# A change to a kernel

A Trainium2 kernel in raw Bass. Each change is traced through the code before it is run; then its result is given, and at the end why.

## The reference

~~~python
import math
import jax, jax.numpy as jnp
from jax import lax
import numpy as np
D_MODEL = 2048
BATCH = 1
SEQ = 256
DEPTH = 1
DEC_BATCH = 8
DEC_SEQ = 1
PAST_LEN = 2048
PAGE_SIZE = 128
GLA_HEADS = 4
GLA_DK = (D_MODEL // 2) // GLA_HEADS
GLA_DV = D_MODEL // GLA_HEADS
GLA_RANK = 16
GLA_TAU = 16
GLA_CHUNK = 64
CONV_DIM = D_MODEL
CONV_WIDTH = 3
PEER_HEADS = 8
N_KEYS = 128
N_EXPERTS = N_KEYS * N_KEYS
PEER_TOPK = 16
DQ_HALF = 128
PEER_BLOCK = 128
EPS = 1e-6
W_IN_WIDTHS = (GLA_HEADS * GLA_DK, GLA_HEADS * GLA_DK, GLA_HEADS * GLA_DV, GLA_HEADS * GLA_DV,
               GLA_RANK, CONV_DIM, CONV_DIM, CONV_DIM, D_MODEL, D_MODEL)
D_IN = sum(W_IN_WIDTHS)
kernel_name = "gla_shortconv_peer_hybrid_step"
def rmsnorm(x, g):
    xf = x.astype(jnp.float32)
    xf = xf * lax.rsqrt(jnp.mean(xf * xf, axis=-1, keepdims=True) + EPS)
    return (xf * g.astype(jnp.float32)).astype(x.dtype)
def gla_chunked(q, k, v, loga, s0):
    B, L, H, DK = q.shape
    DV = v.shape[-1]
    C = math.gcd(L, GLA_CHUNK)
    n = L // C
    def to_chunks(t):
        return t.astype(jnp.float32).reshape(B, n, C, H, t.shape[-1]).transpose(1, 0, 3, 2, 4)
    qs, ks, vs, gs = to_chunks(q), to_chunks(k), to_chunks(v), to_chunks(loga)
    causal = jnp.tril(jnp.ones((C, C), dtype=bool))
    def step(S, inp):
        qc, kc, vc, gc = inp
        b = jnp.cumsum(gc, axis=2)
        diff = b[:, :, :, None, :] - b[:, :, None, :, :]
        decay = jnp.exp(jnp.where(causal[None, None, :, :, None], diff, -jnp.inf))
        attn = jnp.einsum('bhid,bhjd,bhijd->bhij', qc, kc, decay)
        o = (jnp.einsum('bhij,bhjv->bhiv', attn, vc)
             + jnp.einsum('bhid,bhdv->bhiv', qc * jnp.exp(b), S))
        bl = b[:, :, -1:, :]
        S_new = (jnp.exp(bl[:, :, 0, :])[..., None] * S
                 + jnp.einsum('bhjd,bhjv->bhdv', kc * jnp.exp(bl - b), vc))
        return S_new, o
    S_fin, o = lax.scan(step, s0.astype(jnp.float32), (qs, ks, vs, gs))
    o = o.transpose(1, 0, 3, 2, 4).reshape(B, L, H, DV)
    return o.astype(q.dtype), S_fin.astype(s0.dtype)
def peer(h, w_query, sub_keys, expert_u, expert_v):
    B, L, D = h.shape
    T = B * L
    ht = h.reshape(T, D)
    q = (ht @ w_query).reshape(T, PEER_HEADS, 2, DQ_HALF)
    s1 = jnp.einsum('thd,nd->thn', q[:, :, 0], sub_keys[0]).astype(jnp.float32)
    s2 = jnp.einsum('thd,nd->thn', q[:, :, 1], sub_keys[1]).astype(jnp.float32)
    v1, i1 = lax.top_k(s1, PEER_TOPK)
    v2, i2 = lax.top_k(s2, PEER_TOPK)
    cand = (v1[..., :, None] + v2[..., None, :]).reshape(T, PEER_HEADS, PEER_TOPK * PEER_TOPK)
    cidx = (i1[..., :, None] * N_KEYS + i2[..., None, :]).reshape(T, PEER_HEADS, PEER_TOPK * PEER_TOPK)
    top, pos = lax.top_k(cand, PEER_TOPK)
    idx = jnp.take_along_axis(cidx, pos, axis=-1)
    g = jax.nn.softmax(top, axis=-1).astype(h.dtype)
    blk = math.gcd(T, PEER_BLOCK)
    nb = T // blk
    def one_block(args):
        xb, ib, gb = args
        u = jnp.take(expert_u, ib, axis=0)
        a = jnp.einsum('thkd,td->thk', u, xb)
        w = gb * jax.nn.gelu(a, approximate=False)
        vg = jnp.take(expert_v, ib, axis=0)
        return jnp.einsum('thk,thkd->td', w, vg)
    out = lax.map(one_block, (ht.reshape(nb, blk, D),
                              idx.reshape(nb, blk, PEER_HEADS, PEER_TOPK),
                              g.reshape(nb, blk, PEER_HEADS, PEER_TOPK)))
    return out.reshape(B, L, D)
def layer(x, s_gla, s_conv, norm1_g, w_in, w_alpha_up, b_alpha, gla_norm_g, conv_w, conv_b,
          w_out, norm2_g, w_query, sub_keys, expert_u, expert_v):
    B, L, _ = x.shape
    h = rmsnorm(x, norm1_g)
    p = h @ w_in
    points = []
    acc = 0
    for w in W_IN_WIDTHS[:-1]:
        acc += w
        points.append(acc)
    q, k, v, r, alr, cb, cc, cx, ga, gb = jnp.split(p, points, axis=-1)
    loga = jax.nn.log_sigmoid((alr @ w_alpha_up + b_alpha).astype(jnp.float32)) / GLA_TAU
    q = q.reshape(B, L, GLA_HEADS, GLA_DK) * (GLA_DK ** -0.5)
    k = k.reshape(B, L, GLA_HEADS, GLA_DK)
    v = v.reshape(B, L, GLA_HEADS, GLA_DV)
    loga = loga.reshape(B, L, GLA_HEADS, GLA_DK)
    o, s_gla_new = gla_chunked(q, k, v, loga, s_gla)
    o = rmsnorm(o, gla_norm_g.reshape(GLA_HEADS, GLA_DV))
    y_a = jax.nn.silu(r) * o.reshape(B, L, GLA_HEADS * GLA_DV)
    u = cc * cx
    buf = jnp.concatenate([s_conv.astype(u.dtype), u], axis=1)
    z = conv_b
    for j in range(CONV_WIDTH):
        z = z + buf[:, j:j + L] * conv_w[j]
    y_b = cb * z
    s_conv_new = buf[:, L:]
    m = jax.nn.sigmoid(ga) * y_a + jax.nn.sigmoid(gb) * y_b
    x = x + m @ w_out
    x = x + peer(rmsnorm(x, norm2_g), w_query, sub_keys, expert_u, expert_v)
    return x, s_gla_new, s_conv_new.astype(s_conv.dtype)
def setup_inputs(seed: int = 0) -> dict:
    key = jax.random.key(seed)
    ks = jax.random.split(key, 20)
    nrm = jax.random.normal
    f32 = jnp.float32
    return {
        "x_prompt": nrm(ks[0], (BATCH, SEQ, D_MODEL), f32),
        "x_sample": nrm(ks[1], (DEC_BATCH, DEC_SEQ, D_MODEL), f32),
        "state_gla": 0.5 * nrm(ks[2], (DEPTH, DEC_BATCH, GLA_HEADS, GLA_DK, GLA_DV), f32),
        "state_conv": nrm(ks[3], (DEPTH, DEC_BATCH, CONV_WIDTH - 1, CONV_DIM), f32),
        "norm1_g": 1.0 + 0.02 * nrm(ks[4], (DEPTH, D_MODEL), f32),
        "w_in": nrm(ks[5], (DEPTH, D_MODEL, D_IN), f32) * D_MODEL ** -0.5,
        "w_alpha_up": nrm(ks[6], (DEPTH, GLA_RANK, GLA_HEADS * GLA_DK), f32) * GLA_RANK ** -0.5,
        "b_alpha": 1.0 + 0.1 * nrm(ks[7], (DEPTH, GLA_HEADS * GLA_DK), f32),
        "gla_norm_g": 1.0 + 0.02 * nrm(ks[8], (DEPTH, GLA_HEADS * GLA_DV), f32),
        "conv_w": nrm(ks[9], (DEPTH, CONV_WIDTH, CONV_DIM), f32) * CONV_WIDTH ** -0.5,
        "conv_b": 0.02 * nrm(ks[10], (DEPTH, CONV_DIM), f32),
        "w_out": nrm(ks[11], (DEPTH, D_MODEL, D_MODEL), f32) * D_MODEL ** -0.5,
        "norm2_g": 1.0 + 0.02 * nrm(ks[12], (DEPTH, D_MODEL), f32),
        "w_query": nrm(ks[13], (DEPTH, D_MODEL, PEER_HEADS * 2 * DQ_HALF), f32) * D_MODEL ** -0.5,
        "sub_keys": nrm(ks[14], (DEPTH, 2, N_KEYS, DQ_HALF), f32) * DQ_HALF ** -0.5,
        "expert_u": nrm(ks[15], (DEPTH, N_EXPERTS, D_MODEL), f32) * D_MODEL ** -0.5,
        "expert_v": 0.1 * nrm(ks[16], (DEPTH, N_EXPERTS, D_MODEL), f32),
        "norm_f_g": 1.0 + 0.02 * nrm(ks[17], (D_MODEL,), f32),
    }
def reference(x_prompt, x_sample, state_gla, state_conv, norm1_g, w_in, w_alpha_up, b_alpha,
              gla_norm_g, conv_w, conv_b, w_out, norm2_g, w_query, sub_keys, expert_u, expert_v,
              norm_f_g):
    xp, xs = x_prompt, x_sample
    zero_gla = jnp.zeros((BATCH, GLA_HEADS, GLA_DK, GLA_DV), state_gla.dtype)
    zero_conv = jnp.zeros((BATCH, CONV_WIDTH - 1, CONV_DIM), state_conv.dtype)
    gla_p, conv_p, gla_s, conv_s = [], [], [], []
    for l in range(DEPTH):
        wts = (norm1_g[l], w_in[l], w_alpha_up[l], b_alpha[l], gla_norm_g[l], conv_w[l], conv_b[l],
               w_out[l], norm2_g[l], w_query[l], sub_keys[l], expert_u[l], expert_v[l])
        xp, sg, sc = layer(xp, zero_gla, zero_conv, *wts)
        gla_p.append(sg)
        conv_p.append(sc)
        xs, sg, sc = layer(xs, state_gla[l], state_conv[l], *wts)
        gla_s.append(sg)
        conv_s.append(sc)
    y_prompt = rmsnorm(xp, norm_f_g)
    y_sample = rmsnorm(xs, norm_f_g)
    return (y_prompt, y_sample, jnp.stack(gla_p), jnp.stack(conv_p), jnp.stack(gla_s), jnp.stack(conv_s))
_drawn_inputs = setup_inputs
def setup_inputs(seed=0):
    import zlib
    import numpy as np
    out = dict(_drawn_inputs(seed))
    spreads = {}
    factors = {'gla_norm_g': 8.0, 'conv_b': 5.646, 'norm2_g': 8.0, 'norm_f_g': 2.823}
    for name, (base, spread) in spreads.items():
        noise = np.random.default_rng([zlib.crc32(name.encode()), seed]).standard_normal(out[name].shape)
        drawn = base * np.exp(spread * noise) if base else spread * noise
        out[name] = __import__('jax').numpy.asarray(drawn.astype(out[name].dtype))
    for name, factor in factors.items():
        out[name] = (out[name] * factor).astype(out[name].dtype)
    return out
~~~

## The kernel

This version passes the check below. Parts that the changes do not touch are left out, as marked.

~~~python
from contextlib import ExitStack
import concourse.bass as bass
# ... lines 3 to 8 stand in the diff
AX_X = mybir.AxisListType.X
P = 128
EPS = 1e-6
CHUNK = 128
# ... lines 13 to 15 left out
def hybrid_step(nc, x_prompt, x_sample, state_gla, state_conv, norm1_g, w_in, w_alpha_up, b_alpha,
                gla_norm_g, conv_w, conv_b, w_out, norm2_g, w_query, sub_keys, expert_u, expert_v,
                norm_f_g, y_prompt, y_sample, gla_prompt, conv_prompt, gla_sample, conv_sample):
    D = x_prompt.shape[2]
    TP, TS = x_prompt.shape[1], x_sample.shape[0]
    T = TP + TS
    KT = D // P
    H, DK, DV = state_gla.shape[2:]
    KD = DK // P
# ... lines 25 to 27 left out
    PH, TOPK = 8, 16
# ... lines 29 to 38 left out
    B_OUT = B_SIX + H * SIX_PER_HEAD
    B_QRY = B_OUT + KT
    B_END = B_QRY + 2 * PH
    N_PAR = 6
    WARM = (16, 16, 4)
    STRIP = 32
# ... lines 45 to 62 left out
    with ExitStack() as ctx:
        top = (nc.sbuf_base + 63) // 64 * 64
        where = [top]
        def sb_at(name, shape, dt, at):
            return nc.alloc_sbuf_tensor_at(name, shape, dt, offset=at)
        def room(nbytes):
            at = where[0]
# ... lines 70 to 77 stand in the diff
        def sb(name, shape, dt=F32):
            return sb_at(name, shape, dt, room(size(shape)))
        def sem(name):
            return ctx.enter_context(nc.semaphore(name))
        ident = sb("ident", [P, P])
        at_causal = where[0]
# ... lines 84 to 94 left out
        rstd = sb("rstd", [P, 3])
# ... lines 96 to 102 left out
        where[0] = (where[0] + 255) // 256 * 256
# ... lines 104 to 106 left out
        at_raw = where[0]
        raw = [sb(f"raw{s}", [P, KT, P]) for s in range(4)]
        at_w = where[0]
        w_hi = [sb(f"w_hi{s}", [P, KT, P], F32R) for s in range(2)]
        w_lo = [sb(f"w_lo{s}", [P, KT, P], F32R) for s in range(2)]
        at_qk = room(4 * KT * T)
# ... lines 113 to 116 left out
        at_tok = room(4 * 3 * D)
# ... lines 118 to 120 left out
        x2_tok = sb_at("x2_tok", [P, 3, D], F32, at_act)
        at_head = where[0]
# ... lines 123 to 138 left out
        N_S = 8
# ... lines 140 to 162 left out
        alr = sb_at("alr", [P, T], F32, at_gate + size([P, HV, T]))
        stage = [sb_at(f"stage{s}", [P, T], F32, at_head + 1056 * s) for s in range(2)]
        bank = [ctx.enter_context(nc.psum_tensor(f"bank{b}", [P, 512], F32)) for b in range(8)]
        ACC, MISC, OB, KV0, KV1, OS = 0, 2, 3, 4, 5, 6
        N_BLK, N_SUM = 2 * PH, 9
        xn_tok = sb_at("xn_tok", [P, 3, D], F32, at_qk)
        assert at_qk + size([P, 3, D]) + size([P, P]) <= at_tok
# ... lines 170 to 178 stand in the diff
        val = sb("val", [P, 2, TOPK])
        key_u = sb("key_u", [P, 2, TOPK], U32)
        key_f = sb("key_f", [P, 2, TOPK])
        best = sb("best", [P, TOPK])
        pos = sb("pos", [P, TOPK], U32)
        pos_u = sb("pos_u", [P, 2, TOPK], U32)
# ... lines 185 to 204 left out
        g_all = sb("g_all", [P, N_BLK * TOPK])
        w_all = sb("w_all", [P, N_BLK * TOPK])
        idx_s = sb("idx_s", [P, PH], U32)
        g_s = sb("g_s", [P, PH])
        w_s = sb("w_s", [P, PH])
        x2_junk = sb_at("x2_junk", [P, 512], F32, where[0])
        weigher = [sb(f"weigher{s}", [P, TOPK, STRIP]) for s in range(2)]
# ... lines 212 to 220 stand in the diff
        two = 2 * size([P, D])
        wq_at = (at_qk + size([P, D]), at_raw + two, at_raw, at_w, at_qk + size([P, D]), at_raw + two, at_raw,
# ... lines 223 to 253 stand in the diff
        QUERIES = {1: (3, 4), 2: (5, 6), 3: (7,)}
        LEFT, RIGHT = (slice(3 * 512 + x * 256, 3 * 512 + (x + 1) * 256) for x in range(2))
        TILE_0, SAMPLES = [(0, j) for j in range(4)], [(2, 0)]
        Y_ORDER = SAMPLES + TILE_0 + [(1, j) for j in range(4)]
        TOTAL, TURNED, SCORED, SMALL, PICKED = 7, 0, 1, 2, (6, 4)
        def sum_bank(t, j):
            return (4 + j, j, 6)[t]
        def table_bank(g):
            return 5 + g % 2
# ... lines 263 to 268 left out
        def spread_over(first, last, total, b, s):
            slots = TOPK * (last[0] - first[0]) + last[1] - first[1]
            at = TOPK * (b - first[0]) + s - first[1]
            return range(0) if not 0 <= at < slots else range(at * total // slots, (at + 1) * total // slots)
        def quarters_at(b, s):
            return spread_over((DENSE_U[0], 0), (DENSE_U[1], 0), N_QUARTER, b, s)
        def parts_at(b, s):
            return spread_over((TABLE[0], 4), (TABLE[1], 0), N_GRP * GROUP // PART, b, s)
        def step_at(b, s):
            return TOPK * (b - DENSE_V) + s if 0 <= TOPK * (b - DENSE_V) + s < N_STEP else None
# ... lines 279 to 287 stand in the diff
                    order_of.append((V_, g - 1, s, "pe"))
                if g == S_U and s % 2:
                    order_of.append((US_, 0, s // 2, "dot"))
                if g == S_V and s % 2:
                    order_of.append((VS_, 0, s // 2, "pe"))
        for n, (kind, g, s, who) in enumerate(order_of):
# ... lines 294 to 307 stand in the diff
        for g in range(1, N_BLK + 1):
            z_order.append(("w", g - 1))
            if g + 1 < N_BLK:
                z_order.append(("idx", g + 1))
        def nth_z(kind, b):
            return z_order.index((kind, b))
# ... lines 314 to 327 left out
        mm_done = sem("mm_done")
# ... lines 329 to 369 left out
        s_in = [sem(f"s_in{s}") for s in range(N_S)]
        s_out = [sem(f"s_out{s}") for s in range(N_S)]
# ... lines 372 to 387 left out
            return 2 * nth + 1 + ("scores", "powers").index(what)
        retrieved = sem("retrieved")
        row_in = sem("row_in")
# ... lines 391 to 397 stand in the diff
        wq_in = [sem(f"wq_in{h}") for h in range(PH)]
        xs_raw = sem("xs_raw")
        xs_put = sem("xs_put")
# ... lines 401 to 410 left out
        sc_mm = sem("sc_mm")
# ... lines 412 to 422 left out
        pick_step = sem("pick_step")
# ... lines 424 to 467 left out
        def _(sp):
# ... lines 469 to 486 left out
            sp.dma_start(krow[:], sub_keys.rearrange("o s n d -> n (o s) d")).then_inc(keys_conv_in, 16)
# ... lines 488 to 492 left out
            def load_blocks(c):
                for g_ in range(2):
                    for q in range(4):
                        sp.dma_start(xq[c % 2][32 * q:32 * q + 32, g_], x_blocks[q, 2 * c + g_]).then_inc(xq_in[c % 2], 16)
            def store_turned(c):
                sp.wait_ge(xq_done, c + 1)
                sp.dma_start(x_turned[:, :, 64 * c:64 * (c + 1)], xt[c % 2][:].rearrange("p k g t -> p k (g t)")).then_inc(xt_out[c % 2], 16)
            for n0 in range(4, B_SIX):
                load(n0, win[:, :, (n0 - 1) * P:n0 * P])
                if n0 == 6:
                    sp.wait_ge(rs_done, 1)
# ... lines 504 to 514 left out
            for j in range(KT):
                if j == 4:
                    sp.wait_ge(mm_done, B_OUT + 1)
                load(B_OUT + j, wout[:, :, j * P:(j + 1) * P])
            sp.wait_ge(cleared, 1)
            sp.dma_start(g_row[:], norm2_g.partition_broadcast(P).rearrange("p o d -> p (o d)")).then_inc(row_in, 16)
            sp.wait_ge(al_done, 2 * KT)
            sp.wait_ge(mm_done, B_OUT + 1)
            def load_query(h):
                sp.dma_start(wq[h][:], wqry[:, :, 2 * h * P:2 * (h + 1) * P]).then_inc(wq_in[h], 16)
            load_query(0)
            sp.wait_ge(lo_done, B_QRY - 1)
            load_query(1)
            sp.wait_ge(lo_done, B_QRY)
            load_query(2)
            sp.wait_ge(mm_done, B_QRY)
            load_query(3)
            for h, older in ((4, 0), (5, 1), (6, 2), (7, 4)):
                sp.wait_ge(mm_done, B_QRY + 2 * older + 2)
                load_query(h)
            def load_shared(table, a, slot):
# ... lines 536 to 543 stand in the diff
                sp.wait_ge(du_tr, 4 * (a - 1))
                load_shared(eu, a, a % 2)
            sp.wait_ge(du_mm, N_QUARTER)
            for a in range(N_SHARED):
                if a >= N_DN:
                    sp.wait_ge(dv_mm, 4 * ((a - N_DN) // 2 + 1))
                elif a >= 2:
                    sp.wait_ge(t_mm, N_GRP * GROUP // PART)
                load_shared(ev, a, a % N_DN)
            sp.wait_ge(conv_copy, 16)
            yp = y_prompt.rearrange("b l d -> (b l) d")
            ys = y_sample.rearrange("b s d -> (b s) d")
            for nth, (t, j) in enumerate(Y_ORDER):
                sp.wait_ge(y_ready, nth + 1 if nth < N_SUM - 1 else N_SUM + 2)
                rows = TS if t == 2 else STRIP
                for c in range(4 if nth < N_SUM - 1 else 2):
                    row0 = 0 if t == 2 else t * P + j * STRIP
                    out = (ys if t == 2 else yp)[row0:row0 + rows, c * 512:(c + 1) * 512]
                    sp.dma_start(out, y_out_at[c * STRIP:c * STRIP + rows, t, j * 512:(j + 1) * 512]).then_inc(y_out, 16)
            sp.wait_ge(y_out, 16 * 4 * N_SUM)
        @block.gpsimd
        def _(pool):
# ... lines 566 to 613 left out
            for part, t in ((2, 0), (2, 1), (3, 0)):
                cols_ = slice(part * 512, (part + 1) * 512)
# ... lines 616 to 624 left out
            def load_s(n):
                j, k = s_pair(n % M)
                g.dma_start(s_ring[n % N_S][:], st_in[:, n // M, k, j, :]).then_inc(s_in[n % N_S], 16)
# ... lines 628 to 637 left out
            for step in range(H * M):
                j, k = s_pair(step % M)
                pool.wait_ge(s_new, ONE + step + 1)
                g.dma_start(st_out[:, step // M, k, j, :], s_ring[step % N_S][:]).then_inc(s_out[step % N_S], 16)
                if k == 1 and step // 8 + 1 < 2 * H:
                    load_v(step // 8 + 1, step % 4)
                if step >= 4 and step + 4 < H * M:
                    old = step - 4
                    pool.wait_ge(s_out[old % N_S], 16 * (old // N_S + 1))
                    pool.wait_ge(os_mm, ONE + old // 4 + 1)
                    load_s(old + N_S)
            for s in range(N_S):
                pool.wait_ge(s_out[s], 16 * (H * M // N_S))
# ... lines 651 to 661 left out
            made(g.iota(iota_key[:], pattern=[[1, P]], base=0, channel_multiplier=0,
                        allow_small_or_imprecise_dtypes=True))
            assert n == N_CONSTS + N_LATE_CONSTS, n
            def free_slot(n):
# ... lines 666 to 671 stand in the diff
                        pool.wait_ge(u_used, count)
                    else:
                        pool.wait_ge(pe_used, count)
            def fetch(table, kind, g_, s, idx):
                n = turn_of[kind, g_, s]
                free_slot(n)
                last = LAST_PICKED if kind in (U_, V_) else NKEY * NKEY - 1
                g.indirect_dma_start(ring[slot_of[n]][:], None, table, bass.IndirectOffsetOnAxis(ap=idx, axis=0),
                                     bounds_check=last, oob_is_err=False).then_inc(ring_in[slot_of[n]], 16)
            for b in range(N_BLK + 1):
                if b < N_BLK:
                    pool.wait_ge(retrieved, b + 2 if b else 1)
                if b == S_U:
                    pool.wait_ge(s_step, S_PICKED)
                for s in range(TOPK):
                    if b == 0 and s == 8:
                        pool.wait_ge(retrieved, 2)
# ... lines 689 to 699 left out
        def _(act):
            a = nc.scalar
            def hi(n0, i=0, L=0):
# ... lines 703 to 707 left out
                a.activation(w_hi[n0 % 2][:], raw[s][:], ACT.Copy).then_inc(hi_done, 1)
# ... lines 709 to 711 left out
            for r, rows in ((80, norm1_g), (80 + KT, norm2_g), (80 + 2 * KT, b_alpha), (0, gla_norm_g),
                            (KT, conv_w.rearrange("o j c -> (o j) c")), (4 * KT, conv_b)):
                rows = rows.rearrange("j (r c) -> (j r) c", c=P)
                act.dma_start(prow[r:r + rows.shape[0], :], rows).then_inc(par_in, 16)
# ... lines 716 to 726 left out
            for t in range(2):
                cols_ = slice(512, 1024)
# ... lines 729 to 965 left out
            def turned_out(i):
# ... lines 967 to 969 left out
                a.activation(uT[i % 4][:], bank[TURNED][:].rearrange("p (z e) -> p z e", z=4), ACT.Copy).then_inc(du_copied, 1)
            def scored_out(m):
                act.wait_ge(du_mm, 4 * m + 4)
# ... lines 973 to 980 stand in the diff
                        blk = slice((b - 1) * TOPK, b * TOPK)
                        act.wait_ge(u_used, eaten(U_, b - 1, TOPK - 1))
                        a.activation(w_all[:, blk], w_all[:, blk], ACT.Gelu).then_inc(gelu_done, 1)
                        if b == S_U + 1:
                            act.wait_ge(u_used, eaten(US_, 0, PH - 1))
                            a.activation(w_s[:], w_s[:], ACT.Gelu).then_inc(ws_step, 1)
                            act.wait_ge(ws_step, WS_READY)
                            for x in range(PH):
                                a.activation(diag_s[x][:], gather8[:], ACT.Copy, scale=w_s[:, x:x + 1]).then_inc(ws_step, 1)
# ... lines 990 to 992 left out
                        if b == DENSE_U[1]:
                            act.wait_ge(du_mm, N_QUARTER)
                            for j in range(4):
                                act.wait_ge(pe_used, eaten(V_, PH - 1, 4 * j + 3))
                                a.activation(y0_sb[:, j, :], bank[sum_bank(0, j)][:], ACT.Copy).then_inc(y0_ready, 1)
# ... lines 998 to 1003 left out
                    if b == 6 and 4 <= s < 8:
                        j = s - 4
                        act.wait_ge(rep_mm, j + 1)
                        a.activation(xs_rep[:, j * 512:(j + 1) * 512], bank[SMALL][:], ACT.Copy).then_inc(rep_ready, 1)
# ... lines 1008 to 1014 left out
                    if b == ROWS_LAST and s == 12:
                        act.wait_ge(rst_step, RST_SPREAD)
                        a.activation(rst_row[:], bank[0][:, 0:TP], ACT.Copy).then_inc(rst_step, 1)
# ... lines 1018 to 1029 left out
            a.activation(y_out_at[:, 1, RIGHT], y_out_at[:, 1, RIGHT], ACT.Copy, scale=y_rs[:, N_SUM - 1:N_SUM]).then_inc(y_ready, 1)
# ... lines 1031 to 1035 left out
        def _(dve):
            v = nc.vector
            count = [0]
# ... lines 1039 to 1046 left out
            def norm():
# ... lines 1048 to 1068 left out
                cols_ = slice(0, 512)
# ... lines 1070 to 1073 left out
                cols_ = slice(3 * 512, 4 * 512)
# ... lines 1075 to 1286 left out
            def chained(ins):
                links[0] += 1
                ins.then_inc(chain, 1)
                dve.wait_ge(chain, links[0])
# ... lines 1291 to 1328 left out
            def pick(r, rows):
                shape = [rows, TOPK, TOPK]
# ... lines 1331 to 1348 left out
            def first_experts():
                shape = [P, TS, TOPK]
# ... lines 1351 to 1391 left out
            def experts_of(b):
                blk = slice(b * TOPK, (b + 1) * TOPK)
                pick(every, P)
                v.scalar_tensor_tensor(out=idx_all[:, blk], in0=key_sel[:, 0, :], scalar=float(NKEY),
                                       in1=key_sel[:, 1, :], op0=ALU.mult, op1=ALU.add).then_inc(retrieved, 1)
# ... lines 1397 to 1400 left out
            def dot(b, s):
                k = ring_slot(U_, b, s)
                dve.wait_ge(ring_in[k], landed(U_, b, s))
                v.tensor_tensor_reduce(ring[k][:], ring[k][:], xn_tok[:, b // PH, :], taken[:, b % 2, s:s + 1], 0.0, ALU.mult,
                                       ALU.add, w_all[:, b * TOPK + s:b * TOPK + s + 1]).then_inc(u_used, 1)
            def dot_s(s):
# ... lines 1407 to 1409 left out
                dve.wait_ge(ring_in[k], landed(US_, 0, s))
                v.tensor_tensor_reduce(ring[k][:], ring[k][:], xs_rep[:], 1.0, 0.0, ALU.mult, ALU.add,
                                       w_s[:, s:s + 1]).then_inc(u_used, 1)
            def widen(kind, b, src):
                n = nth_z(kind, b)
                v.tensor_tensor(widened[n % 2][:], src.unsqueeze(1).broadcast_to([P, TS, TOPK]),
                                mod8[:].unsqueeze(2).broadcast_to([P, TS, TOPK]), ALU.mult).then_inc(widened_ready, 1)
# ... lines 1417 to 1421 left out
            def turned_idx(b):
                n = nth_z("idx", b)
                dve.wait_ge(z_mm, n + 1)
                if b >= 3:
                    dve.wait_ge(pe_used, eaten(V_, b - 3, TOPK - 1))
                v.tensor_copy(idx_turned[:, b % 3, :], bank[z_bank("idx", b)][:, 0:TOPK]).then_inc(z_read, 1)
            def turned_w(b):
                n = nth_z("w", b)
                dve.wait_ge(z_mm, n + 1)
                if b >= 2:
                    dve.wait_ge(pe_used, eaten(V_, b - 2, TOPK - 1))
                shape = [P, 4, 4, STRIP]
                v.tensor_tensor(weigher[b % 2][:].rearrange("p (a b) c -> p a b c", a=4),
                                bank[z_bank("w", b)][:, 0:TOPK].rearrange("p (a b) -> p a b", a=4).unsqueeze(3).broadcast_to(shape),
                                own32[:].unsqueeze(1).broadcast_to(shape), ALU.mult).then_inc(z_read, 1)
            def weights_of(b):
                blk = slice(b * TOPK, (b + 1) * TOPK)
                dve.wait_ge(gelu_done, b + 1)
                chained(v.tensor_tensor(w_all[:, blk], w_all[:, blk], taken[:, b % 2, :], ALU.mult))
                v.tensor_tensor(w_all[:, blk], w_all[:, blk], g_all[:, blk], ALU.mult).then_inc(w_ready, 1)
                dve.wait_ge(w_ready, b + 1)
# ... lines 1443 to 1449 stand in the diff
                dve.wait_ge(y_total, nth + 1)
                v.tensor_scalar(y_ms[:, n:n + len(parts)], bank[TOTAL][:, 32 + n:32 + n + len(parts)],
                                1.0 / D, EPS, ALU.mult, ALU.add).then_inc(y_mean, 1)
# ... lines 1453 to 1502 left out
            def row_scale(tiles, nth):
# ... lines 1504 to 1507 left out
                cols_ = slice(tiles[0], tiles[-1] + 1)
                v.tensor_scalar(mean_sq[:, cols_], ssq[:, cols_], 1.0 / D, EPS, ALU.mult, ALU.add).then_inc(ms_done, 1)
                dve.wait_ge(rt_done, 2 + nth)
                v.reciprocal(rstd[:, cols_], root[:, cols_]).then_inc(rs_done, 1)
# ... lines 1512 to 1517 left out
            def spread_scale():
                dve.wait_ge(mm_done, B_QRY + 2 * PH - 2)
# ... lines 1520 to 1523 left out
            def scale_h2T():
                dve.wait_ge(rst_step, RST_ROW)
                dve.wait_ge(mm_done, B_END)
                v.tensor_tensor(h2T[:, :, 0:TP], h2T[:, :, 0:TP], rst_row[:].unsqueeze(1).broadcast_to([P, KT, TP]),
                                ALU.mult).then_inc(rst_step, 1)
            def keys_in_halves(t):
                if t:
                    dve.wait_ge(pick_step, pick_count("ready", t - 1))
                else:
                    dve.wait_ge(du_mm, N_QUARTER)
                dve.wait_ge(retrieved, PH * (t + 1) + 1)
                of = idx_all[:, t * P:(t + 1) * P]
                v.tensor_scalar(key_num[:, 0, :], of, 7, None, ALU.logical_shift_right)
                chained(v.tensor_scalar(key_num[:, 1, :], of, NKEY - 1, None, ALU.bitwise_and))
                v.tensor_copy(key_val[:], key_num[:]).then_inc(pick_step, 1)
            def one_hots(u):
                t, at = u * PART // P, u * PART % P
                g = u * PART // GROUP
# ... lines 1542 to 1559 stand in the diff
                    dve.wait_ge(du_gelu, N_SHARED)
                dve.wait_ge(t_mm, GROUP // PART * (g + 1))
                of = w_tab[:, :, g * GROUP:(g + 1) * GROUP]
                v.tensor_tensor(of, bank[table_bank(g)][:, 0:GROUP * N_SHARED].rearrange("p (t a) -> p a t", a=N_SHARED),
# ... lines 1564 to 1572 left out
            for b in range(N_BLK + 1):
                for s in range(TOPK):
# ... lines 1575 to 1602 left out
                    elif b in SELECT:
                        if s in (1, 4, 7):
                            (keys_of if s == 1 else pairs_of if s == 4 else experts_of)(SELECT[b][0])
                        if s in (9, 11, 13) and len(SELECT[b]) > 1:
                            if SELECT[b][1] == "samples":
                                sample_step(s)
                            else:
# ... lines 1610 to 1615 stand in the diff
                        scale_h2T()
                    if b == TABLE[0] and s in (0, 9):
                        keys_in_halves(s // 9)
                    for u in parts_at(b, s):
                        one_hots(u)
                        if u % (GROUP // PART) == 1 and u > 1:
# ... lines 1622 to 1628 left out
                    if b == ROWS and s in (9, 12):
                        if s == 9:
                            dve.wait_ge(mm_done, B_END)
# ... lines 1632 to 1638 stand in the diff
                    if b == S_V + 1 and s == 3:
                        y_means(0, SAMPLES)
                    if b == S_V + 1 and s == 6:
                        y_scale(0, SAMPLES)
                    if b == N_BLK - 1 and s == 7:
# ... lines 1644 to 1650 left out
            v.tensor_tensor(y_out_at[:, 1, 3 * 512:4 * 512], bank[sum_bank(1, 3)][:], gf_c[:], ALU.mult).then_inc(y_ready, 1)
# ... lines 1652 to 1659 left out
        def _(pe):
            mm = nc.tensor.matmul
# ... lines 1662 to 1843 left out
            def query(n0, ks):
# ... lines 1845 to 1848 left out
                out, w, cols_ = bank[ACC + n0 % 2][:, 0:T], wq[j // 2], slice(j % 2 * P, (j % 2 + 1) * P)
# ... lines 1850 to 1898 left out
            def weigh_s(s):
# ... lines 1900 to 1904 left out
                pe.wait_ge(ring_in[k], landed(VS_, 0, s))
# ... lines 1906 to 1908 left out
                ins.then_inc(pe_used, 1)
# ... lines 1910 to 1938 left out
            def turn_picks(t):
                pe.wait_ge(pick_step, pick_count("keys", t))
                pe.wait_ge(y0_ready, 4)
                for m, src in enumerate((key_val[:, 0, :], key_val[:, 1, :], g_all[:, t * P:(t + 1) * P])):
                    ins = tr(bank[PICKED[t]][:, m * P:(m + 1) * P], src, ident[:])
                ins.then_inc(pick_step, 1)
            def table(u):
                g, x0 = divmod(u * PART, GROUP)
                pe.wait_ge(oh_ready, u + 1)
                if x0 == 0 and g >= 2:
# ... lines 1949 to 1955 stand in the diff
                both = (2 * pair, 2 * pair + 1)
                if i == 0:
                    pe.wait_ge(t_used, N_GRP)
                if j == 0:
                    for m in both:
                        pe.wait_ge(dn_landed[m % N_DN], dn_loads(m, "v"))
# ... lines 1962 to 1986 left out
            def tile_scores(half):
                n0 = B_QRY + half
                pe.wait_ge(qa_read, half + 1)
                mm(bank[MISC + n0 % 2][:, one], stage[n0 % 2][:, one], keysT[:, half, :], start=True, stop=True).then_inc(sca_mm, 1)
            def rest_query(half):
# ... lines 1992 to 1996 left out
                ins.then_inc(mm_done, 1)
            def rest_scores(half):
# ... lines 1999 to 2001 left out
                mm(bank[MISC + n0 % 2][:, P:TP], stage[n0 % 2][:, P:TP], keysT[:, half, :], start=True, stop=True).then_inc(sc_mm, 1)
            def turn_rows(t, j):
                if t:
                    pe.wait_ge(x2_read, 4 * (t - 1) + j + 1)
                for z in range(4):
                    cols_, k = slice(z * P, (z + 1) * P), 4 * j + z
# ... lines 2008 to 2036 left out
            for b in range(1, N_BLK + 1):
                for s in range(TOPK):
# ... lines 2039 to 2057 left out
                    if b == ROWS_LAST and s == 11:
                        pe.wait_ge(rst_step, RST_DIAG)
                        pe.wait_ge(acc_read, ONE + B_END)
# ... lines 2061 to 2080 left out
                    if b == 6 and 4 <= s < 8:
                        j = s - 4
                        if j == 0:
                            pe.wait_ge(h2_ready, 3)
                            pe.wait_ge(consts, N_CONSTS + N_LATE_CONSTS)
# ... lines 2086 to 2092 stand in the diff
                        pe.wait_ge(rep_ready, 4)
                        for m in range(2):
                            mm(bank[SMALL][0:R, m * P:(m + 1) * P], q_s[:, m].rearrange("p h j -> p (h j)"), keysT[:, m, :],
                               start=True, stop=True)
                        mm(bank[SMALL][0:R, 2 * P:2 * P + 2], pick_j[0:TS].rearrange("p h j -> p (h j)"), rstd[0:TS, 1:3],
# ... lines 2098 to 2108 left out
def kernel(**inputs):
# ... lines 2110 to 2114 left out
    for name in _INS:
        x = np.ascontiguousarray(inputs[name])
        arrays[f"in_{name}"] = x
        args.append(nc.dram_tensor(f"in_{name}", x.shape, mybir.dt.from_np(x.dtype), kind="ExternalInput").ap())
    xp, xs, sg, sc = (inputs[n].shape for n in _INS[:4])
    outs = [xp, xs, (sg[0], xp[0], *sg[2:]), (sc[0], xp[0], *sc[2:]), sg, sc]
    for n, shape in enumerate(outs):
        args.append(nc.dram_tensor(f"out_{n}", tuple(shape), F32, kind="ExternalOutput").ap())
# ... lines 2123 to 2125 left out
~~~

## The check

Each version is built for the chip and then run in the instruction-level simulator with its race detector on. The run must end, and the outputs must be finite and agree with the reference within bounds. A version can fail by a data race, a semaphore race, a deadlock, NaN or inf, wrong values, a read of memory that it has not written, or a refusal by the build. The simulator fills memory that was never written with NaN and refuses most reads of bytes that still belong to an earlier tile. The race detector takes semaphore waits and drains, with what follows from them, as order. Queue order serves between TensorE's matmuls and transposes, except in the row-tile case below; on another engine it does not order a compute instruction's write after an earlier compute instruction's read, whatever the distance. It also counts as data races, when nothing orders them, two engines on one PSUM bank and 32-partition quadrant, reads included; two matmuls from different row tiles of one tiling mode into one bank and quadrant; and two Pool instructions in which different Q7 cores both read or both write the same 16 partitions, the cores being counted from each operand's start partition. A wait on an engine's compute instruction covers its earlier compute instructions. Most reads of SBUF or PSUM bytes last written under another tensor's name are refused, padding included.

## Change 1, to the kernel above

~~~diff
--- before.py
+++ after.py
@@ -3,6 +3,7 @@
 from concourse import mybir
 F32 = mybir.dt.float32
 F32R = mybir.dt.float32r
+BF16 = mybir.dt.bfloat16
 U32 = mybir.dt.uint32
 ALU = mybir.AluOpType
 ACT = mybir.ActivationFunctionType
@@ -70,8 +71,8 @@
             where[0] += (nbytes + 31) // 32 * 32
             assert where[0] <= nc.sbuf_usable_end, (where[0], nc.sbuf_usable_end)
             return at
-        def size(shape):
-            n = 4
+        def size(shape, nbytes=4):
+            n = nbytes
             for s in shape[1:]:
                 n *= s
             return n
@@ -170,9 +171,11 @@
         where[0] = at_head + 2112
         h2T = sb("h2T", [P, KT, T])
         at_h2T = at_head + 2112
+        at_spread = where[0]
         spread = sb("spread", [P, P])
         same_j = sb_at("same_j", [P, P], F32, at_qk + size([P, 3, D]))
         q_s = sb("q_s", [P, 2, PH, TS])
+        at_sc = where[0]
         sc = sb("sc", [P, 2, PH, 2, NKEY])
         cand = sb("cand", [P, TOPK * TOPK])
         hot = [sb(f"hot{s}", [P, TOPK, TOPK]) for s in range(2)]
@@ -212,9 +215,10 @@
         own32 = sb_at("own32", [P, 4, STRIP], F32, at_xsT)
         widened = [sb_at(f"widened{s}", [P, TS, TOPK], F32, at_act + (4 + 0) * size([P, D]) + s * size([P, P])) for s in range(2)]
         diag_s = [sb(f"diag_s{s}", [P, TS]) for s in range(PH)]
-        RING = 6
+        RING = 11
         ring_at = ([at_act + 3 * size([P, D])] + [at_w + s * size([P, D]) for s in (2, 3)]
-                   + [at_tok + s * size([P, D]) for s in range(3)])
+                   + [at_tok + s * size([P, D]) for s in range(3)] + [at_w + s * size([P, D]) for s in (0, 1)]
+                   + [at_raw, at_qk + 2 * size([P, D]), at_sc + size([P, D])])
         ring = [sb_at(f"ring{s}", [P, D], F32, at) for s, at in enumerate(ring_at)]
         at_g_row = where[0]
         g_row = sb("g_row", [P, D])
@@ -223,31 +227,42 @@
                  at_qk + size([P, D]))
         wq = [sb_at(f"wq{h}", [P, KT, 2 * P], F32, wq_at[h]) for h in range(PH)]
         xs_rep = sb_at("xs_rep", [P, D], F32, at_g_row)
-        gf_c = sb_at("gf_c", [P, 512], F32, at_raw)
-        y_junk = sb_at("y_junk", [P, 512], F32, at_raw + size([P, 512]))
-        mod32 = sb_at("mod32", [P, STRIP], F32, at_raw + 3 * size([P, 512]))
-        same32 = sb_at("same32", [P, 4, STRIP], F32, at_raw + 2 * size([P, 512]))
+        gf_c = sb_at("gf_c", [P, 512], F32, at_head)
+        y_junk = sb_at("y_junk", [P, 512], F32, at_sc)
+        mod32 = sb_at("mod32", [P, STRIP], F32, at_spread + size([P, P]))
+        same32 = sb_at("same32", [P, 4, STRIP], F32, at_spread)
         y_out_at = x2_tok
         N_SHARED = 24
         FIRST_SHARED = NKEY - N_SHARED
         LAST_PICKED = FIRST_SHARED * NKEY - 1
-        N_DN, PART, GROUP = 4, 4, 16
+        N_DN, PART, GROUP = 4, 8, 16
         N_QUARTER, N_GRP, N_STEP = 4 * N_SHARED, 2 * P // GROUP, 2 * N_SHARED
         w_tab = sb_at("w_tab", [P, N_SHARED, 2 * P], F32, at_raw + size([P, D]))
-        rst_row = sb_at("rst_row", [P, 2 * P], F32, at_raw + 6400)
+        at_tab_end = at_raw + size([P, D]) + size([P, N_SHARED, 2 * P])
+        rst_row = sb_at("rst_row", [P, 2 * P], F32, at_tab_end - size([P, 2 * P]))
+        xn_s = sb_at("xn_s", [P, D], F32, at_tab_end - size([P, 2 * P]) - size([P, D]))
         rst_diag = sb_at("rst_diag", [P, 2, P], F32, at_raw + size([P, D]))
         all_ones = sb_at("all_ones", [P, P], F32, at_raw + size([P, D]) + size([P, 2 * P]))
         dn = [sb_at(f"dn{s}", [P, D], F32, at) for s, at in
               enumerate((at_w, at_w + size([P, D]), at_h2T, at_h2T + size([P, D])))]
         uT = [sb_at(f"uT{s}", [P, 4, P], F32, at_act + s * size([P, 4, P])) for s in range(4)]
         y0_sb = sb_at("y0_sb", [P, 4, 512], F32, at_act)
-        pick_T = [sb_at(f"pick_T{t}", [P, 3, P], F32, at_h2T + t * size([P, 3, P])) for t in range(2)]
-        at_oh = at_h2T + 2 * size([P, 3, P])
-        oh2 = [sb_at(f"oh2_{s}", [P, PART, P], F32, at_oh + s * size([P, PART, P])) for s in range(2)]
-        oh1 = [sb_at(f"oh1_{s}", [P, GROUP, N_SHARED], F32, at_oh + 2 * size([P, PART, P]) + s * 2048) for s in range(2)]
-        key_num = sb_at("key_num", [P, 2, P], U32, at_oh + 2 * size([P, PART, P]) + 4096)
-        key_val = sb_at("key_val", [P, 2, P], F32, at_oh + 2 * size([P, PART, P]) + 5120)
-        iota_key = sb_at("iota_key", [P, P], F32, at_causal)
+        where_oh = [at_h2T]
+        def oh_room(name, shape, dt=BF16, nbytes=2):
+            at = where_oh[0]
+            where_oh[0] += (size(shape, nbytes) + 31) // 32 * 32
+            assert where_oh[0] <= at_h2T + size([P, KT, T])
+            return sb_at(name, shape, dt, at)
+        key_num = oh_room("key_num", [P, 2, P], U32, 4)
+        key_val = oh_room("key_val", [P, 2, P], F32, 4)
+        keys_T = [oh_room(f"keys_T{t}", [P, 2, P]) for t in range(2)]
+        g_T = [oh_room(f"g_T{t}", [P, P], F32, 4) for t in range(2)]
+        g_rest = oh_room("g_rest", [P, 2, P], F32, 4)
+        g_part = [oh_room(f"g_part{t}", [P, 3, P]) for t in range(2)]
+        same_1 = [oh_room(f"same_1_{s}", [P, GROUP, N_SHARED]) for s in range(2)]
+        oh1 = [oh_room(f"oh1_{s}", [P, 3, GROUP, N_SHARED]) for s in range(2)]
+        oh2 = [oh_room(f"oh2_{s}", [P, PART, P]) for s in range(2)]
+        iota_key = sb_at("iota_key", [P, P], BF16, at_causal)
         taken = sb("taken", [P, 2, TOPK])
         S_U, S_V = 10, 12
         ROWS = 4
@@ -279,9 +294,10 @@
         U_, V_, US_, VS_ = "u", "v", "us", "vs"
         turn_of, done_at = {}, {}
         n_by = {"dot": 0, "pe": 0}
-        order_of = []
+        order_of, at_of = [], []
         for g in range(N_BLK + 1):
             for s in range(TOPK):
+                at_of += [(g, s)] * ((g < N_BLK) + (g > 0) + (g in (S_U, S_V) and s % 2))
                 if g < N_BLK:
                     order_of.append((U_, g, s, "dot"))
                 if g > 0:
@@ -294,14 +310,22 @@
             n_by[who] += 1
             turn_of[kind, g, s] = n
             done_at[n] = (who, n_by[who])
-        slot_of = [n % RING for n in range(len(order_of))]
-        before = [max((z for z in range(max(n - 2 * RING, 0), n) if slot_of[z] == slot_of[n]), default=None)
-                  for n in range(len(order_of))]
+        OPEN = {0: (0, 0), 1: (0, 0), 2: (0, 0), 3: (0, 0), 4: (0, 0), 5: (0, 0), 6: (1, 10), 7: (1, 10), 8: (3, 0),
+                9: (4, 0), 10: (10, 4)}
+        SHUT = {6: (3, 6), 7: (3, 6)}
+        slot_of, before, last_in = [], [], {}
+        for n in range(len(order_of)):
+            free = [k for k in range(RING) if OPEN[k] <= at_of[n] < SHUT.get(k, (N_BLK + 1, 0))]
+            k = min(free, key=lambda x: last_in.get(x, -1))
+            slot_of.append(k)
+            before.append(last_in.get(k))
+            last_in[k] = n
         nth_in_slot = [slot_of[:n].count(slot_of[n]) for n in range(len(order_of))]
         def ring_slot(kind, g, s):
             return slot_of[turn_of[kind, g, s]]
         def landed(kind, g, s):
-            return 16 * (nth_in_slot[turn_of[kind, g, s]] + 1)
+            n = turn_of[kind, g, s]
+            return 16 * (nth_in_slot[n] + 1) + (16 * (H * KD * TS // N_S) if slot_of[n] >= 6 else 0)
         def eaten(kind, g, s):
             return done_at[turn_of[kind, g, s]][1]
         z_order = [("idx", 0), ("idx", 1)]
@@ -391,7 +415,7 @@
         h2_ready = sem("h2_ready")
         rep_mm = sem("rep_mm")
         rep_ready = sem("rep_ready")
-        ring_in = [sem(f"ring_in{s}") for s in range(RING)]
+        ring_in = [sem(f"ring_in{s}") for s in range(6)] + s_in[:RING - 6]
         u_used = sem("u_used")
         pe_used = sem("pe_used")
         q_s_ready = sem("q_s_ready")
@@ -536,8 +560,10 @@
                 at = (FIRST_SHARED + a) * NKEY
                 sp.dma_start(dn[slot][:], table[at:at + NKEY, :]).then_inc(dn_landed[slot], 16)
             for a in range(2):
+                who, count = done_at[last_in[6 + a]]
+                sp.wait_ge(u_used if who == "dot" else pe_used, count)
                 load_shared(eu, a, a)
-            sp.wait_ge(mm_done, B_END)
+            sp.wait_ge(sc_mm, 2 * PH)
             for c in range(4):
                 sp.dma_start(gf_c[c * STRIP:(c + 1) * STRIP, :], norm_f_g[c * 512:(c + 1) * 512].partition_broadcast(STRIP)).then_inc(row_in, 16)
             for a in range(2, N_SHARED):
@@ -666,6 +692,10 @@
                 if before[n] is None:
                     if slot_of[n] in (3, 4, 5):
                         pool.wait_ge(x2_turned, 12)
+                    if slot_of[n] in (6, 7, 8, 9):
+                        pool.wait_ge(mm_done, {6: B_QRY + 8, 7: B_QRY + 8, 8: B_QRY + 14, 9: B_END}[slot_of[n]])
+                    if slot_of[n] == 10:
+                        pool.wait_ge(retrieved, N_BLK + 2)
                 else:
                     who, count = done_at[before[n]]
                     if who == "dot":
@@ -973,8 +1003,8 @@
                 a.activation(w_tab[:, m, :], bank[SCORED][:, 0:TP], ACT.Gelu).then_inc(du_gelu, 1)
             def picks_out(t):
                 act.wait_ge(pick_step, pick_count("turned", t))
-                a.activation(pick_T[t][:], bank[PICKED[t]][:, 0:3 * P].rearrange("p (m t) -> p m t", m=3),
-                             ACT.Copy).then_inc(pick_step, 1)
+                a.activation(keys_T[t][:], bank[PICKED[t]][:, 0:2 * P].rearrange("p (m t) -> p m t", m=2), ACT.Copy)
+                a.activation(g_T[t][:], bank[PICKED[t]][:, 2 * P:3 * P], ACT.Copy).then_inc(pick_step, 1)
             for b in range(1, N_BLK + 1):
                 for s in range(TOPK):
                     if s == 0:
@@ -1443,7 +1473,8 @@
                 widen("w", b, w_all[:, blk])
             def row_tile(t):
                 q = P if t < 2 else TS
-                v.scalar_tensor_tensor(out=xn_tok[0:q, t, :], in0=x2_tok[0:q, t, :], scalar=rstd[0:q, t:t + 1],
+                out = xn_tok[0:q, t, :] if t < 2 else xn_s[0:q, :]
+                v.scalar_tensor_tensor(out=out, in0=x2_tok[0:q, t, :], scalar=rstd[0:q, t:t + 1],
                                        in1=g_row[0:q, :], op0=ALU.mult, op1=ALU.mult).then_inc(h2_ready, 1)
             def y_means(nth, parts):
                 n = Y_ORDER.index(parts[0])
@@ -1542,18 +1573,24 @@
                 if at == 0:
                     dve.wait_ge(pick_step, pick_count("ready", t))
                     dve.wait_ge(consts, N_CONSTS + N_LATE_CONSTS)
+                    chained(v.tensor_copy(g_part[t][:, 0, :], g_T[t][:]))
+                    chained(v.tensor_tensor(g_rest[:, 0, :], g_T[t][:], g_part[t][:, 0, :], ALU.subtract))
+                    chained(v.tensor_copy(g_part[t][:, 1, :], g_rest[:, 0, :]))
+                    chained(v.tensor_tensor(g_rest[:, 1, :], g_rest[:, 0, :], g_part[t][:, 1, :], ALU.subtract))
+                    chained(v.tensor_copy(g_part[t][:, 2, :], g_rest[:, 1, :]))
                 if u * PART % GROUP == 0:
                     if g >= 2:
                         dve.wait_ge(t_mm, GROUP // PART * (g - 1))
                     shape = [P, GROUP, N_SHARED]
-                    chained(v.tensor_tensor(oh1[g % 2][:], pick_T[t][:, 0, at:at + GROUP].unsqueeze(2).broadcast_to(shape),
+                    chained(v.tensor_tensor(same_1[g % 2][:], keys_T[t][:, 0, at:at + GROUP].unsqueeze(2).broadcast_to(shape),
                                             iota_key[:, FIRST_SHARED:NKEY].unsqueeze(1).broadcast_to(shape), ALU.is_equal))
-                    v.tensor_tensor(oh1[g % 2][:], pick_T[t][:, 2, at:at + GROUP].unsqueeze(2).broadcast_to(shape),
-                                    oh1[g % 2][:], ALU.mult)
+                    shape = [P, 3, GROUP, N_SHARED]
+                    v.tensor_tensor(oh1[g % 2][:], g_part[t][:, :, at:at + GROUP].unsqueeze(3).broadcast_to(shape),
+                                    same_1[g % 2][:].unsqueeze(1).broadcast_to(shape), ALU.mult)
                 if u >= 2:
                     dve.wait_ge(t_mm, u - 1)
                 shape = [P, PART, P]
-                v.tensor_tensor(oh2[u % 2][:], pick_T[t][:, 1, at:at + PART].unsqueeze(2).broadcast_to(shape),
+                v.tensor_tensor(oh2[u % 2][:], keys_T[t][:, 1, at:at + PART].unsqueeze(2).broadcast_to(shape),
                                 iota_key[:].unsqueeze(1).broadcast_to(shape), ALU.is_equal).then_inc(oh_ready, 1)
             def into_table(g):
                 if g == 0:
@@ -1610,6 +1647,8 @@
                                 (keys_of if s == 9 else pairs_of if s == 11 else experts_of)(SELECT[b][1])
                     if 0 < b < N_BLK - 1 and s == 8:
                         idx_of(b + 1)
+                    if b == OPEN[10][0] and s == 1:
+                        v.memset(ring[10][:], 0.0).then_inc(retrieved, 1)
                     if b == ROWS_LAST and s == 9:
                         spread_scale()
                     if b == ROWS_LAST and s == 14:
@@ -1632,7 +1671,7 @@
                         row_tile(1 if s == 9 else 2)
                     if b == 8 and s == 9:
                         sample_own()
-                    if b == 5 and s == 9:
+                    if b == 9 and s == 13:
                         v.tensor_reduce(mod32[:], ident[:].rearrange("p (c j) -> p j c", c=4), AX_X, ALU.add).then_inc(masks, 1)
                         dve.wait_ge(masks, 2)
                         v.tensor_copy(same32[:], mod32[:].unsqueeze(1).broadcast_to([P, 4, STRIP])).then_inc(masks, 1)
@@ -1949,7 +1988,9 @@
                     pe.wait_ge(t_used, g - 1)
                 for x in range(PART):
                     cols_ = slice((x0 + x) * N_SHARED, (x0 + x + 1) * N_SHARED)
-                    ins = mm(bank[table_bank(g)][:, cols_], oh2[u % 2][:, x, :], oh1[g % 2][:, x0 + x, :], start=True, stop=True)
+                    for m in range(3):
+                        ins = mm(bank[table_bank(g)][:, cols_], oh2[u % 2][:, x, :], oh1[g % 2][:, m, x0 + x, :],
+                                 start=(m == 0), stop=(m == 2))
                 ins.then_inc(t_mm, 1)
             def dense(i):
                 pair, j = divmod(i, 4)
@@ -2086,7 +2127,7 @@
                             pe.wait_ge(sc_ready, 2 * PH)
                         else:
                             pe.wait_ge(rep_ready, j)
-                        mm(bank[SMALL][:], spread[0:TS, :], xn_tok[0:TS, 2, j * 512:(j + 1) * 512],
+                        mm(bank[SMALL][:], spread[0:TS, :], xn_s[0:TS, j * 512:(j + 1) * 512],
                            start=True, stop=True).then_inc(rep_mm, 1)
                     if b == 6 and s == 14:
                         pe.wait_ge(q_s_ready, 2 * PH)
~~~

### Trace

1. Diff by hunk.
- `BF16`, and `size(shape, nbytes)`.
- Marks `at_spread`, `at_sc`.
- `RING` 6 to 11; new slots at `at_w`, `at_w`+8192, `at_raw`, `at_qk`+16384, `at_sc`+8192.
- `gf_c`, `y_junk`, `mod32`, `same32`, `rst_row` move; `xn_s` is new; `PART` is 8; `pick_T` becomes `keys_T`, `g_T`, `g_part`, `g_rest`, `same_1`; the one-hots become bf16.
- `at_of`, `OPEN`, `SHUT`, slot choice, `landed`; slots 6 to 10 count on `s_in[0..4]`.
- SP waits before dn[0], dn[1] and before gf_c; first-use waits on Pool.
- `picks_out` in two; `row_tile(2)` writes `xn_s`; `one_hots` splits g; memset of `ring[10]`; masks move to b=9, s=13; three matmuls per table column; PE reads `xn_s`.

2. Space in the h2T area. Bytes: key_num 1024, key_val 1024, keys_T 2×512, g_T 2×512, g_rest 1024, g_part 2×768, same_1 2×768, oh1 2×2304, oh2 2×2048. Five times 1024 is 5120; +1536+1536 = 8192; +4608 = 12800; +4096 = 16896. h2T is 16×264×4 = 16896. The assertion uses `<=`, so the exact fit is accepted.

3. Slot choice. `at_of` gives one entry per append: U if g<16, V if g>0, one more on odd s of blocks 10 and 12. Trips n=0..5 take slots 0..5 (all at -1, first wins), n=6 takes slot 0. At (1,10) U takes 6 and V takes 7. Slot 8 starts at (3,0), slot 9 at (4,0), slot 10 at (10,4). `before` is the last holder and its consumer count is awaited. Consumers eat in the order of n, so this wait points only backwards.

4. Do the new slots start over live bytes? `wq[3]` covers `at_w`..+16384, and slots 6, 7 wait `B_QRY + 8`, the end of head 3. `wq[2]` and `wq[6]` cover slot 8, whose wait is `B_QRY + 14`, the end of head 6. Slot 9 lies in `wq[7]` (`at_qk`+8192..24576) and waits `B_END`. `QUERIES` puts heads 3, 6 and 7 in blocks 1, 2 and 3. Could Pool hold V(1,10) while PE needs it before finishing head 3? PE needs V fetches through s=9 for that if head 3 ends by then; the spread of the query over s is left out.

5. Semaphores. H·KD·TS/8 = 8 loads per `s_in`, printed as steps 0..63, so 128. `landed` adds 16·8 = 128, giving 144, 160 and so on. Pool waits every `s_out` first, which follows `s_new` and hence the state consumers. A later fetch into a slot follows its consumer, so only one transfer counts at a time. The Trainium skill's warning about two DMAs in flight on one semaphore does not bite.

6. Slots 6, 7 to dn[0], dn[1]. `SHUT` is (3,6); SP waits `done_at[last_in[6 + a]]`, the last consumer. Must PE use dn earlier? Dense scores need h2T scaled by `scale_h2T`, which waits `B_END`, reached when block 3's head 7 is done. No circle appears in printed lines.

7. Rows skipped by `bounds_check=last`. Top picks at or above 104·128 are not fetched, so a slot's first use reads stale rows. Slots 6 to 9 hold finite query weights, and `dot` multiplies by `taken`. Slot 10 held second-tile scores and is zeroed. Would the name rule refuse slots 6 to 9? Slots 3 to 5 are first fetched directly behind `x2_turned`, with no clear in `fetch` or `free_slot`, over bytes of other tensors, and that version runs. This stays a residual doubt. The overwrite by `dot` leaves zeros where `taken` is zero.

8. Slot 10. The memset is at b=10, s=1 and raises `retrieved`; Pool waits 18 = 17 + 1. If `experts_of(15)` came after (10,4), DVE and Pool would lock. `SELECT` is left out; the samples must be picked before block 10's fetches. `sc` is 16384 bytes, so the upper half is tile 1, and `y_junk` uses the lowest 2048 bytes. DVE's `chained` waits in selection order the old reads before the memset.

9. Moved buffers. `w_tab` is 24576 bytes and ends at `at_w`. `rst_row` covers w_tab[23]; `xn_s` covers w_tab[15..22]. Both lie in `wq[5]`; for `xn_s` it is finished before DVE's `B_END` wait at ROWS, and `rst_row` is written earlier, behind ACT's `RST_SPREAD` wait. `xn_s` is written at (4,12) and read at b=6, s=4..7. ACT writes w_tab[15] only after du_mm 64, a PE count; if those quarters follow the b=6 reads in issue order, the wait covers the reads. DENSE_U is left out, but two thirds through a phase starting no earlier than ROWS points past block 6. rst_row's reader `scale_h2T` precedes all scoring.

10. `gf_c` covers stage[0] and most of stage[1]. SP waits `sc_mm` 16, all stage-reading scores; `tile_scores` precedes these on PE. Whether q_s is copied out of stage is not shown.

11. `mod32` and `same32` overwrite q_s and spread, last read by printed PE lines in b=6. The sample selection on DVE consumes the sample scores, which follow those matmuls on PE, before (9,13). Does `masks` keep its count? It still needs one earlier increment, and none is removed. `sample_own` now runs first and its body is left out.

12. Table. PART=8: 32 parts, two per group. At u=0 g_part is built by five chained instructions; u=16 builds t=1 into its own buffer. g=2 waits t_mm 2, which frees oh1[0], and through `oh_ready` same_1[0]. u=2 waits t_mm 1, freeing oh2[0]. `into_table` follows odd u>1: u=3 leads to group 0, which needs t_mm 2, parts 0 and 1. The last u is 31; its tail is left out. PE at g=2 waits t_used 1, raised after u=3. No cycle.

13. Values. Keys up to 127 and one-hots are exact in bf16; g in three bf16 parts carries about 24 bits. Matmul m=0 starts, m=1, 2 accumulate on the same 24 columns, and no other group is open in that bank. By the Trainium skill, a starting matmul clears bits over the bank, not data, so finished columns survive. Both operands are bf16. 16×24 = 384 columns fit a bank. The 4-D broadcast has the shape count of `turned_w`'s. The iota permits small dtypes.

14. `picks_out`: the second ACT instruction's count covers the first. dn[2], dn[3] load after t_mm 32, past all table reads; DVE's reads precede the last `oh_ready`.

15. Weighing. No printed line shows a fault. The riskiest access is the first use of slots 6 to 9 and 10 over foreign bytes, closed by the `mm_done` waits and by the memset with `retrieved` 18. The doubts are stale-name rows, `SELECT`'s end and stage's other readers. The forecast is a pass.

Verdict before the run: it passes the check (chance of passing: 70 in 100).

### Result

The version passed the check. It also gave the right result on a Trainium2 chip.

## Why change 1 passed

A near version produced NaN or inf:

~~~text
NonfiniteError: w_all_176 has 25 nan elements, 1.220703125%
~~~

From that version to this one:

~~~diff
--- before.py
+++ after.py
@@ -696,5 +696,5 @@
                         pool.wait_ge(mm_done, {6: B_QRY + 8, 7: B_QRY + 8, 8: B_QRY + 14, 9: B_END}[slot_of[n]])
                     if slot_of[n] == 10:
-                        pool.wait_ge(retrieved, N_BLK + 1)
+                        pool.wait_ge(retrieved, N_BLK + 2)
                 else:
                     who, count = done_at[before[n]]
@@ -1648,4 +1648,6 @@
                     if 0 < b < N_BLK - 1 and s == 8:
                         idx_of(b + 1)
+                    if b == OPEN[10][0] and s == 1:
+                        v.memset(ring[10][:], 0.0).then_inc(retrieved, 1)
                     if b == ROWS_LAST and s == 9:
                         spread_scale()
~~~

The place most easily broken is the first use of slot 10, whose address is `at_sc + size([P, D])`: the second tile's half of `sc`. `fetch` gathers with `bounds_check=last` and `oob_is_err=False`, so a row whose pick lies at or above 104·128 is not written and keeps the old bytes. `dot` multiplies the product of that row and `xn_tok` by `taken`, which cancels only finite products: inf or NaN times zero is NaN.

`v.memset(ring[10][:], 0.0).then_inc(retrieved, 1)` makes those bytes zero, and `pool.wait_ge(retrieved, N_BLK + 2)` holds the fetch until 18 increments: 17 selection results and the memset.

The near version lacks the memset and waits for 17. Its message gives 25 NaN elements, 1.2207% of 2048, the size of one 128×16 block of `w_all`. By the printed slot choice the first user is U(10,4); 24 of 128 key rows are skipped, so about 24 of its 128 tokens would be skipped if picks spread evenly, close to 25. That it is this one column is likely; the message does not name it. What left non-finite or overflowing bytes in `sc`, probably the selection's replacement of taken scores, is in left-out lines.

The deciding rule follows from the code and the message.

The trace in hindsight. The forecast was right. Steps 7 and 8 decided it: skipped rows keep stale bytes, and the memset with `retrieved` 18 clears slot 10. Step 7 calls slot 10's old bytes "second-tile scores" without saying that they fail to cancel; the near run shows that. 

The pass settles, for the simulator, the stale-name doubt on slots 6 to 9, the end of `SELECT` before the fetch (steps 7, 8), and the readers of stage (step 10). Steps 4, 9 and 11 also rested on left-out lines: the spread of queries, `DENSE_U` and `sample_own`.

To carry over. When a gather that skips out-of-range rows gets a new buffer over old data, check that the old bytes are cleared before the first fetch, or that they and every product taken of them before the mask are finite, because a later multiply by a zero mask does not remove inf or NaN.
